# A change to a kernel

A Trainium2 kernel in raw Bass for eight cores. Each change is traced through the code before it is run; then its result is given, and at the end why.

## The inputs

From the reference program:

~~~python
D_MODEL = 1024
BATCH = 4
SEQ = 4096
DEPTH = 1
GLA_HEADS = 4
GLA_DK = D_MODEL // 2
GLA_DV = D_MODEL
GLA_HEAD_K = GLA_DK // GLA_HEADS
GLA_HEAD_V = GLA_DV // GLA_HEADS
GATE_RANK = 16
GATE_TAU = 16.0
CHUNK = 64
CONV_WIDTH = D_MODEL
CONV_K = 3
D_FF = 4 * D_MODEL
EPS = 1e-6
N_MOD = 6
SPLITS = [GLA_DK, GLA_DK, GLA_DV, GLA_DV, GATE_RANK,
          CONV_WIDTH, CONV_WIDTH, CONV_WIDTH, D_MODEL, D_MODEL]
IN_WIDTH = sum(SPLITS)
SPLIT_IDX = [int(s) for s in np.cumsum(SPLITS)[:-1]]
kernel_name = "hybrid_gla_shortconv_adaln_block"
def setup_inputs(seed: int = 0) -> dict:
    key = jax.random.key(seed)
    ks = jax.random.split(key, 20)
    L, D = DEPTH, D_MODEL
    nrm = lambda k, shape, s: jax.random.normal(k, shape, jnp.float32) * s
    return {
        "x": jax.random.normal(ks[0], (BATCH, SEQ, D), jnp.float32),
        "c": jax.random.normal(ks[1], (BATCH, D), jnp.float32),
        "w_ada": nrm(ks[2], (L, D, N_MOD * D), 0.2 * D ** -0.5),
        "b_ada": nrm(ks[3], (L, N_MOD * D), 0.02),
        "norm1_w": 1.0 + nrm(ks[4], (L, D), 0.02),
        "w_in": nrm(ks[5], (L, D, IN_WIDTH), D ** -0.5),
        "w_gate_up": nrm(ks[6], (L, GATE_RANK, GLA_DK), GATE_RANK ** -0.5),
        "b_gate": nrm(ks[7], (L, GLA_DK), 0.02),
        "gla_norm_w": 1.0 + nrm(ks[8], (L, GLA_HEAD_V), 0.02),
        "conv_w": nrm(ks[9], (L, CONV_K, CONV_WIDTH), CONV_K ** -0.5),
        "w_proj_a": nrm(ks[10], (L, GLA_DV, D), GLA_DV ** -0.5),
        "w_proj_b": nrm(ks[11], (L, CONV_WIDTH, D), CONV_WIDTH ** -0.5),
        "w_out": nrm(ks[12], (L, D, D), D ** -0.5),
        "norm2_w": 1.0 + nrm(ks[13], (L, D), 0.02),
        "w_mlp1": nrm(ks[14], (L, D, D_FF), D ** -0.5),
        "w_mlp2": nrm(ks[15], (L, D_FF, D), D_FF ** -0.5),
        "final_norm_w": 1.0 + nrm(ks[16], (D,), 0.02),
    }
~~~

## The kernel

This version passes the check below. Parts that the changes do not touch are left out, as marked.

~~~python
import numpy as np
from contextlib import ExitStack
import concourse.bass as bass
import concourse.mybir as mybir
from concourse.bass_utils import run_bass_kernel_spmd
F32 = mybir.dt.float32
BF16 = mybir.dt.bfloat16
AF = mybir.ActivationFunctionType
ALU = mybir.AluOpType
D = 1024
SUBS = (17, 15)
NTMP = 6
EPS = 1e-6
# ... lines 14 to 20 left out
class Ev:
    __slots__ = ("eng", "sem", "val", "know", "dma")
    def __init__(self, eng, sem, val, know, dma):
        self.eng, self.sem, self.val, self.know, self.dma = eng, sem, val, know, dma
class Prog:
# ... lines 26 to 34 left out
    def op(self, eng, fn, reads=(), writes=(), dma=None, cost=0.2):
        if isinstance(eng, str):
            eng, fn, cost = (eng,), (fn,), (cost,)
        self.ops.append((eng, fn, list(reads), list(writes), dma, cost))
    def schedule(self, sizes):
# ... lines 40 to 43 left out
        users, first = {}, [[] for _ in range(n)]
        touch = [[] for _ in range(n)]
        for i, (eng, fn, reads, writes, dma, cost) in enumerate(self.ops):
# ... lines 47 to 63 left out
            if dma is not None:
                if dma in sem_last:
                    preds[i].add(sem_last[dma])
                sem_last[dma] = i
# ... lines 68 to 79 left out
        def fit(i, oldest):
            t, got = 0.0, []
# ... lines 82 to 93 left out
        while len(order) < n:
            best = None
            for e in self.ENGS:
                cand = None
                for j, i in enumerate(todo[e][:WINDOW[e]]):
                    if left[i]:
                        continue
                    st, got = max(free[e], ready[i]), []
                    if first[i]:
                        t, got = fit(i, j == 0)
# ... lines 104 to 121 left out
            _, st, i, e, got = best
            engs, fn, reads, writes, dma, cost = self.ops[i]
# ... lines 124 to 126 left out
            cost = cost[engs.index(e)]
# ... lines 128 to 156 left out
    def emit_all(self, order):
        for i, c in order:
            engs, fns, reads, writes, dma, _ = self.ops[i]
            self.emit(engs[c], fns[c], reads, writes, dma)
    def emit(self, eng, fn, reads, writes, dma):
# ... lines 162 to 176 left out
        for ev in sorted(dict.fromkeys(deps), key=lambda ev: -ev.val):
            if kn.get(ev.sem, 0) >= ev.val:
                continue
            waits[ev.sem] = max(waits.get(ev.sem, 0), ev.val)
# ... lines 181 to 183 left out
        if fn is None:
            self.streams[eng].append((list(waits.items()), None, None, 0))
            return
        if is_dma:
            sem = dma
            self.dcnt[sem] = self.dcnt.get(sem, 0) + 16
            val = self.dcnt[sem]
            amt = 16
        else:
            sem = "E_" + eng
# ... lines 194 to 197 left out
        evk[sem] = val
        ev = Ev(eng, sem, val, evk, is_dma)
# ... lines 200 to 204 left out
        self.streams[eng].append((list(waits.items()), fn, sem, amt))
# ... lines 206 to 209 left out
class Buf:
    def __init__(self, nc, base, name, shape, dt, off):
        self.t = nc.alloc_sbuf_tensor_at(name, [128] + list(shape), dt, offset=base + off)
# ... lines 213 to 215 left out
    def k(self, *spans):
        out = []
        for a, n in (spans or ((0, self.n),)):
            lo, hi = self.off + a * self.es, self.off + (a + n) * self.es
            out += [("S", i) for i in range(lo // BLK, (hi + BLK - 1) // BLK)]
        return out
class Tile:
    def __init__(self, i, s0, n, prev):
        self.i, self.s0, self.n, self.w, self.prev = i, s0, n, 128 * n, prev
def tiles(widths, prev):
    out, s0 = [], 0
    for i, n in enumerate(widths):
        out.append(Tile(i, s0, n, prev))
# ... lines 229 to 235 stand in the diff
    for qd in range(4):
        p += [("w1", 2 * qd), ("w1", 2 * qd + 1), ("w2", 2 * qd), ("w2", 2 * qd + 1)]
    return p
def weave(*lists):
    tot = [max(sum(c for c, _ in l), 1e-9) for l in lists]
    pos = [0] * len(lists)
    done = [0.0] * len(lists)
    while any(pos[i] < len(l) for i, l in enumerate(lists)):
        i = min((i for i, l in enumerate(lists) if pos[i] < len(l)), key=lambda i: done[i] / tot[i])
# ... lines 245 to 248 left out
def build_nc():
# ... lines 250 to 254 left out
    W = {
# ... lines 256 to 268 left out
    with ExitStack() as es:
        def sb(name, shape, dt):
            return es.enter_context(nc.sbuf_tensor(name, shape, dt))
        wlr = sb("wlr", [128, 8, 128], BF16)
# ... lines 273 to 275 left out
        hTh = sb("hTh", [128, 8, 2], BF16)
        cst = sb("cst", [128, NCONST], F32)
        ident = sb("ident", [128, 128], BF16)
        ce = sb("ce", [128, 8], F32)
        cact = sb("cact", [128, 8], F32)
        cact_bf = sb("cact_bf", [128, 8], BF16)
        sh_bf = sb("sh_bf", [128, 8], BF16)
        modT = sb("modT", [128, 32], F32)
        a1T = sb("a1T", [128, 8], F32)
        a2T = sb("a2T", [128, 8], F32)
        ss = sb("ss", [128, 4], F32)
        lnv = sb("lnv", [128, 4], F32)
        rstd = sb("rstd", [128, 4], F32)
# ... lines 289 to 294 stand in the diff
        done1 = sb("done1", [128, 4], F32)
        nbg = sb("nbg", [128, 4], F32)
        base = (nc.sbuf_base + 63) // 64 * 64
        KB = 1024
        psf = [es.enter_context(nc.psum_tensor(f"psf{i}", [128, 512], F32)) for i in range(8)]
        psb = [p_[:, :].bitcast(BF16) for p_ in psf]
        views = {}
        def record(P, place, first):
            main = tiles((4, 4, 3, 3, 3) if first else (4, 4, 4, 3), False)
            past = [] if first else tiles((4, 4, 3, 3, 3), True)
            seq = past + main
            NS = SUBS[0 if first else 1]
            NT = len(main)
            NW = 4 if first else 5
            oA = NW * 8 * KB
            oB = oA + (34 if first else 32) * KB
            oD = oB + (68 if first else 64) * KB
            oE = oD + (34 if first else 32) * KB
            oF = oE + 8 * KB
            oT = oF + 14 * KB
            def B(name, shape, dt, off):
                if (name, first) not in views:
                    views[name, first] = Buf(nc, base, name + ("_a" if first else "_b"), shape, dt, off)
                return views[name, first]
            wsl = [B(f"wsl{i}", [4096], BF16, i * 8 * KB) for i in range(NW)]
            hT = [B(f"hT{t.i}", [8, t.w], BF16, oA + t.s0 * 2 * KB) for t in main]
            hTp = [B(f"hTp{t.i}", [8, t.w], BF16, oA + (16 + (t.i + 1) % 2 * 8) * KB) for t in past]
# ... lines 322 to 327 stand in the diff
            x1 = [B(f"x1_{i}", [1024], F32, oB + i * 4 * KB) for i in range(NS)]
            if first:
                w32q = B("w32q", [8, 512], F32, oB)
                w32k = B("w32k", [8, 512], F32, oB + 16 * KB)
                xb = B("xb", [4, 1024], F32, oB + 48 * KB)
                xnb = [B(f"xnb{i}", [4, 1024], BF16, oB + (32 + 8 * i) * KB) for i in range(2)]
                xns = {("m", i): xnb[j] for i, j in enumerate((0, 1, 0, 1, 1))}
                v0_off, vsel = oB + 24 * KB, 1
            else:
                xb = B("xb", [4, 1024], F32, oB + 32 * KB)
                xnb = [B(f"xnb{i}", [4, 1024], BF16, oB + o * KB) for i, o in enumerate((0, 8, 48, 56))]
# ... lines 339 to 342 left out
            kdT = [B(f"kdT{i}", [4, 512], BF16, oD + 12 * KB * i + 4 * KB) for i in range(2)]
            ke = [B(f"ke{i}", [4, 512], BF16, oD + 12 * KB * i + 8 * KB) for i in range(2)]
            v_sb = [B("v0", [4, 1024], BF16, v0_off), B("v1", [4, 1024], BF16, oD + 24 * KB)]
            xn32 = B("xn32", [1024], F32, oD)
# ... lines 347 to 349 left out
            kd32 = B("kd32", [4, 128], F32, oD + 14 * KB)
# ... lines 351 to 361 left out
            identf = B("identf", [128], F32, oF + 13 * KB)
# ... lines 363 to 371 left out
            def A(out, in_, func, r, w, **kw):
                P.op("act", lambda e: e.activation(out=out, in_=in_, func=func, **kw), r, w,
                     cost=0.19 + 0.00083 * size(in_) + (0.2 if "accum_out" in kw else 0.0))
            def V(fn, out, r, w, fixed=0.13, each=0.00109):
                P.op("dve", fn, r, w, cost=fixed + each * size(out))
            def Vtt(out, a, b, op, r, w):
                V(lambda e: e.tensor_tensor(out=out, in0=a, in1=b, op=op), out, r, w)
            def Vts(out, a, s1, s2, op0, op1, r, w):
                V(lambda e: e.tensor_scalar(out=out, in0=a, scalar1=s1, scalar2=s2, op0=op0, op1=op1), out, r, w, each=0.0008)
            def Vsmul(out, a, s, r, w):
                V(lambda e: e.tensor_scalar_mul(out=out, in0=a, scalar1=s), out, r, w, each=0.0008)
# ... lines 383 to 386 left out
            def Vstt(out, a, s, b, op0, op1, r, w, **kw):
                V(lambda e: e.scalar_tensor_tensor(out=out, in0=a, scalar=s, in1=b, op0=op0, op1=op1, **kw), out, r, w)
            def sumsq_of(j_, x_, acc, r, w):
                A(j_, x_, AF.Square, r, w, accum_out=acc)
            def AV(out, in_, r, w, scale=None, bias=None):
                kw = {} if scale is None else {"scale": scale}
                if bias is not None:
                    kw["bias"] = bias
                func = AF.Copy if bias is None else AF.Identity
                def av(e):
                    if scale is None:
                        return e.tensor_copy(out=out, in_=in_)
                    if bias is None:
                        return e.tensor_scalar_mul(out=out, in0=in_, scalar1=scale)
                    return e.tensor_scalar(out=out, in0=in_, scalar1=scale, scalar2=bias, op0=ALU.mult, op1=ALU.add)
                P.op(("act", "dve"), (lambda e: e.activation(out=out, in_=in_, func=func, **kw), av), r, w,
                     cost=(0.19 + 0.00083 * size(in_), 0.13 + 0.0008 * size(in_)))
            def Vcopy(out, a, r, w):
                V(lambda e: e.tensor_copy(out=out, in_=a), out, r, w, each=0.0008)
            def Vscan(out, d0, d1, r, w, initial=0.0):
                V(lambda e: e.tensor_tensor_scan(out=out, data0=d0, data1=d1, initial=initial, op0=ALU.mult, op1=ALU.add), out, r, w,
                  each=0.0022)
            def MM(mms, r, w):
                def fn(e):
                    ins = None
                    for (o, l, rh, st, sp_) in mms:
                        ins = e.matmul(out=o, lhsT=l, rhs=rh, start=st, stop=sp_)
                    return ins
                P.op("pe", fn, r, w, cost=0.05 + sum(max(0.027, 0.000418 * size(m[2]) * (4 if m[2].dtype == F32 else 1)) for m in mms))
            def TR(trs, r, w, idn=None):
                idn = ident if idn is None else idn
                def fn(e):
                    ins = None
                    for (o, i) in trs:
# ... lines 421 to 426 stand in the diff
                k = (kind, made[0]) + more
                return (0, [k]) if place is None else (place[k], None)
            def bank():
                b, k = where("ps")
                return psf[b], k or [("bank", b)], psb[b]
            def tmp():
                i, k = where("tmp")
                return tmps[i].t, k or tmps[i].k()
            def tmp2():
                i, k = where("tmp", 2)
                return tmp_pairs[i // 2].t, k or tmp_pairs[i // 2].k()
            plan_ = plan()
            wi = [0]
            wd = [0]
            def rec_load(j, after=()):
                name, i = plan_[j]
                if first and name in ("k", "q"):
# ... lines 444 to 450 stand in the diff
                for kc in range(8):
                    AV(wsl[j % NW].t[:, kc * 512:(kc + 1) * 512], w32.t[:, kc, :],
# ... lines 453 to 461 stand in the diff
            def done_w(n=1, after=()):
                for _ in range(n):
                    j = wd[0] + NW
                    wd[0] += 1
                    if j < len(plan_):
                        rec_load(j, after)
            def hbuf(T):
                return hTp[T.i] if T.prev else hT[T.i]
            cT = cst[:, C_CT:C_CT + 8]
            def xload(T, after=(), eng="sp"):
                src = x_prev if T.prev else x_cur
                for s in range(T.n):
                    P.op(eng, lambda e, s=s: e.dma_start(out=xb.t[:, s, :], in_=src[T.s0 + s]), list(after),
                         xb.k((s * 1024, 1024)), dma=(f"x{s}" if eng == "sp" else f"p{s}"), cost=1.9)
            P.op("sp", lambda e: e.dma_start(out=cst[:, :], in_=consts_d), [], ["cst"], dma="c0")
            xload(seq[0], eng="pool")
# ... lines 478 to 491 stand in the diff
                 identf.k(), identf.k())
            P.op("pool", lambda e: e.memset(cmask[:, :], 1.0), [], ["cmask"])
            P.op("pool", lambda e: e.affine_select(out=cmask[:, :], in_=cmask[:, :], pattern=[[1, 128]],
                                                   compare_op=ALU.is_ge, fill=0.0, base=0, channel_multiplier=-1),
                 ["cmask"], ["cmask"])
            P.op("pool", lambda e: e.memset(smask[:, :], 1.0), [], ["smask"])
            P.op("pool", lambda e: e.memset(wg6[:, :], 0.0), [], ["wg6"])
            if not first:
                P.op("pool", lambda e: e.memset(Bx.t[:, :, 0:1], 0.0), [], Bx.k())
            P.op("pool", lambda e: e.memset(done1[:, :], 1.0), [], ["done1"])
            for s in range(4):
                P.op("pool", lambda e, s=s: e.memset(smask[:, s * 128:s * 128 + 1], 0.0), ["smask"], ["smask"])
            A(ce[:, :], cT, AF.Exp, ["cst"], ["ce"], scale=-1.0)
            Vcopy(ident[:, :], identf.t[:, :], identf.k(), ["ident"])
            Vsadd(ce[:, :], ce[:, :], 1.0, ["ce"], ["ce"])
            P.op("dve", lambda e: e.reciprocal(out=ce[:, :], in_=ce[:, :]), ["ce"], ["ce"])
            Vtt(cact[:, :], ce[:, :], cT, ALU.mult, ["ce", "cst"], ["cact"])
            Vcopy(cact_bf[:, :], cact[:, :], ["cact"], ["cactbf"])
            Vsmul(nbg[:, :], cst[:, C_BG:C_BG + 4], -1.0, ["cst"], ["nbg"])
            WG = ["wg6"] + [("wg6", r) for r in (0, 16, 32, 64, 80, 96)]
            def ada(ci):
                wt, wk = use("ada", ci)
                fm = {0: 0, 1: 0, 2: 1, 3: 1, 6: 2, 7: 2, 8: 3, 9: 3}
                p_, pk, _ = bank()
                if ci in fm:
                    j0 = fm[ci] * 8 + (ci % 2) * 4
                    MM([(p_[:, jj:jj + 1], wt[:, kc, jj * 128:(jj + 1) * 128], cact_bf[:, kc:kc + 1], kc == 0, kc == 7)
                        for jj in range(4) for kc in range(8)], [wk, "cactbf"], pk + [("free", wk[1])])
                    Vtt(modT[:, j0:j0 + 4], p_[:, 0:4], cst[:, C_BADA + j0:C_BADA + j0 + 4], ALU.add,
                        pk + ["cst"], [("modT", j0)])
                else:
                    b_ = gb[0] if ci in (4, 5) else gb[1]
                    o = (ci % 2) * 512
                    MM([(p_[:, :], cbm.t[:, kc, :], wt[:, kc, :], kc == 0, kc == 7) for kc in range(8)], [wk] + cbm.k(), pk)
                    Vtt(b_.t[:, o:o + 512], p_[:, :], b_.t[:, o:o + 512], ALU.add, pk + b_.k((o, 512)), b_.k((o, 512)))
            def mod_finish(which):
                sc0, nw0, dst, key = (8, C_N1, a1T, "a1T") if which == 1 else (24, C_N2, a2T, "a2T")
                Vsadd(dst[:, :], modT[:, sc0:sc0 + 8], 1.0, [("modT", sc0), ("modT", sc0 + 4)], [key])
                Vtt(dst[:, :], dst[:, :], cst[:, nw0:nw0 + 8], ALU.mult, [key, "cst"], [key])
            def xn_of(T):
                return xns["p" if T.prev else "m", T.i]
            LNV = [("lnv", s_) for s_ in range(4)]
            RSTD = [("rstd", s_) for s_ in range(4)]
            def sq(T, s):
                if T.prev or T.i < 2:
                    j_, jk = junk.t[:, :], junk.k()
                else:
                    j_, jk = tmp()
                    j_ = j_[:, :].bitcast(BF16)
                sumsq_of(j_, xb.t[:, s, :], ss[:, s:s + 1], xb.k((s * 1024, 1024)), jk + [("ss", s)])
                if T in seq[0:2]:
                    A(lnv[:, s:s + 1], ss[:, s:s + 1], AF.Ln, [("ss", s)], [("lnv", s)], scale=1.0 / D, bias=EPS)
                    A(rstd[:, s:s + 1], lnv[:, s:s + 1], AF.Exp, [("lnv", s)], [("rstd", s)], scale=-0.5)
                elif s == T.n - 1:
                    A(lnv[:, 0:T.n], ss[:, 0:T.n], AF.Ln, [("ss", s_) for s_ in range(T.n)], LNV, scale=1.0 / D, bias=EPS)
                    A(rstd[:, 0:T.n], lnv[:, 0:T.n], AF.Exp, LNV, RSTD, scale=-0.5)
# ... lines 548 to 554 stand in the diff
                return [(0.01, lambda s=s: sq(T, s)) for s in range(T.n)]
            def xs_pieces(T):
                return [(0.01, lambda s=s: xscale(T, s)) for s in range(T.n)]
            def xnk(T):
                return xn_of(T).k((0, T.n * 1024))
            def tr_piece(T, kc):
# ... lines 561 to 580 stand in the diff
                return (1.73, f)
            e2p = {}
            lrp = {}
            def gate_pieces(T):
                w = T.w
                single = T is seq[0]
                def scan(g_):
                    gk = Bt.k((g_ * 512, w))
                    if T.prev:
# ... lines 590 to 593 left out
                def f(h):
                    p_, pk, _ = bank()
                    lr_, lk = lrp[0]
                    MM([(p_[:, 0:w], wg6[:, h * 128:(h + 1) * 128], lr_, True, True)], WG + lk, pk)
# ... lines 598 to 616 left out
                def piece(h):
                    def run():
                        f(h)
                        if h == 3 and not T.prev:
                            last()
                    return run
                return [(0.25, piece(h)) for h in range(4)]
            def weights(T):
                w = T.w
                if T is seq[0]:
                    for h in range(4):
                        e2, e2k = tmp()
                        A(e2[:, 0:w], Bx.t[:, h, 0:w], AF.Exp, Bx.k((h * 514, w)), e2k, scale=-1.0 / 16.0)
                        e2p[h] = (e2[:, 0:w], e2k)
                    return
                for h in (0, 2):
                    e2, e2k = tmp2()
                    A(e2[:, :, 0:w], Bx.t[:, h:h + 2, 0:w], AF.Exp, Bx.k((h * 514, 514 + w)), e2k, scale=-1.0 / 16.0)
# ... lines 635 to 649 stand in the diff
                def f():
                    _, pk, pb = bank()
                    TR([(pb[:, s * 128:(s + 1) * 128], kdT[par].t[:, h, s * 128:(s + 1) * 128]) for s in range(T.n)],
                       kdT[par].k((h * 512, T.w)), pk)
                    AV(ke[par].t[:, h, 0:T.w], pb[:, 0:T.w], pk, ke[par].k((h * 512, T.w)))
                return (0.25, f)
            mbank = {}
            def m_piece(T, h, n):
                xn, end = xn_of(T), T is past[-1]
                def f():
                    if n == 0:
                        if T.i == 0:
                            mbank[h] = bank()
                        p_, pk, _ = mbank[h]
                    else:
                        p_, pk, _ = bank()
                    MM([(p_[:, :], ke[0].t[:, h, s * 128:(s + 1) * 128], xn.t[:, s, n * 512:(n + 1) * 512],
                         s == 0 and (n == 1 or T.i == 0), s == T.n - 1 and (n == 1 or end)) for s in range(T.n)],
                       ke[0].k((h * 512, T.w)) + xnk(T) + (pk if n == 0 and T.i else []), pk)
                    mk = Mf.k((h * 512, 512))
                    bk = Mb.k((h * 1024 + n * 512, 512))
                    if n == 0:
                        if end:
                            AV(Mb.t[:, h, 0:512], p_[:, :], pk, bk)
                    elif T.i == 0:
                        AV(Mf.t[:, h, :], p_[:, :], pk, mk)
                    elif not end:
                        Vtt(Mf.t[:, h, :], Mf.t[:, h, :], p_[:, :], ALU.add, mk + pk, mk)
                    else:
                        Vtt(Mb.t[:, h, 512:1024], Mf.t[:, h, :], p_[:, :], ALU.add, mk + pk, bk)
                return (0.86, f)
            def special_front():
# ... lines 682 to 688 stand in the diff
                            ALU.mult, ALU.add, pk + ["a1T", ("modT", 0), ("modT", 4)], h32T.k((kc * 128, 128)))
# ... lines 690 to 696 stand in the diff
            for g in range(8):
                Vcopy(wlr[:, :, g * 16:(g + 1) * 16], wlrs.t[:, :, :], wlrs.k(), ["wlr"])
            part = [wgp[1][0][:, :].bitcast(BF16)[0:16, j * 512:(j + 1) * 512] for j in range(2)] + [
                wgp[2][0][:, :].bitcast(BF16)[0:16, 0:512]]
            pk_ = [wgp[1][1], wgp[1][1], wgp[2][1]]
            wf, wr = wgp[0][0][0:16, :], wgp[3][0][0:16, :]
            Vcopy(part[0], wf, wgp[0][1], pk_[0])
            Vtt(wr, wf, part[0], ALU.subtract, wgp[0][1] + pk_[0], wgp[3][1])
            Vcopy(part[1], wr, wgp[3][1], pk_[1])
            Vtt(part[2], wr, part[1], ALU.subtract, wgp[3][1] + pk_[1], pk_[2])
            for n, (row, j) in enumerate(((0, 0), (16, 1), (32, 2), (64, 0), (80, 1), (96, 0))):
                P.op("sp", lambda e, row=row, j=j: e.dma_start(out=wg6[row:row + 16, :], in_=part[j]), pk_[j] + ["wg6"],
                     [("wg6", row)], dma=f"g{n}")
            hold = []
            for kp in range(4):
                _, pk, pb = bank()
# ... lines 713 to 745 stand in the diff
            for T in past:
                i = T.i
                nx, nn = seq[i + 1], seq[i + 2]
                if i < 2:
                    done_w(1, xb.k())
                elif i == 2:
                    done_w(2, xb.k())
                tr = [tr_piece(nx, kc) for kc in range(8)]
# ... lines 754 to 767 stand in the diff
                    ms = ms[2:]
                if nx.prev:
                    weights(nx)
                run(ms)
                if i + 3 < len(past) + 2:
                    xload(seq[i + 3])
            wq, wqk = use("q", 0)
            wqk = cast("q") if first else [wqk]
            wv = [use("v", n) for n in range(2)]
            def q_piece(T, h):
                par, w, h_ = T.i % 2, T.w, hT[T.i]
                fine = first and T.i == 0
                w0 = 128 if fine else 0
                def f():
                    E1, E1k = tmp()
                    A(E1[:, 0:w], Bt.t[:, h, 0:w], AF.Exp, Bt.k((h * 512, w)), E1k, scale=-1.0 / 16.0)
                    p_, pk, _ = bank()
                    hs = slice(h * 128, (h + 1) * 128)
                    MM([(p_[:, w0:w], wq[:, kc, hs], h_.t[:, kc, w0:w], kc == 0, kc == 7) for kc in range(8)], wqk + h_.k(), pk)
                    if fine:
                        MM([(p_[:, 0:128], w32q.t[:, kc, hs], h32T.t[:, kc, :], kc == 0, kc == 7) for kc in range(8)],
                           w32q.k() + h32T.k(), pk)
                    Vstt(qdT[par].t[:, h, 0:w], p_[:, 0:w], 128.0 ** -0.5, E1[:, 0:w], ALU.mult, ALU.mult, pk + E1k,
                         qdT[par].k((h * 512, w)))
                    if fine:
                        Vstt(qd32.t[:, h, :], p_[:, 0:128], 128.0 ** -0.5, E1[:, 0:128], ALU.mult, ALU.mult, pk + E1k,
                             qd32.k((h * 128, 128)))
                return (1.73, f)
# ... lines 796 to 814 stand in the diff
            def v_piece(T, n, s):
                vb, h_ = v_of(T), hT[T.i]
                def f():
                    p_, pk, _ = bank()
                    wv_, wvk = wv[n]
                    MM([(p_[:, :], h_.t[:, kc, s * 128:(s + 1) * 128], wv_[:, kc, :], kc == 0, kc == 7) for kc in range(8)],
                       [wvk] + h_.k(), pk)
                    o = vb.t[:, s, n * 512:(n + 1) * 512]
                    vk = vb.k((s * 1024 + n * 512, 512))
                    AV(o, p_[:, :], pk, vk)
                return (1.73, f)
            def s0_pieces():
                def shw(n):
                    def f():
                        p_, pk, _ = bank()
                        MM([(p_[0:1, :], sh_bf[:, kc:kc + 1], wv[n][0][:, kc, :], kc == 0, kc == 7) for kc in range(8)],
                           ["shbf", wv[n][1]], pk)
# ... lines 832 to 838 left out
                def tr(kc):
                    def f():
                        _, pk, pb = bank()
                        TR([(pb[:, h * 128:(h + 1) * 128], Mb.t[:, h, kc * 128:(kc + 1) * 128]) for h in range(4)], Mb.k(), pk)
                        rd = pk + ["a1T"]
# ... lines 844 to 863 left out
            def gla_pieces(T):
                par = T.i % 2
# ... lines 866 to 909 left out
                def phaseO(s):
                    cs = slice(s * 128, (s + 1) * 128)
                    g = T.s0 + s
                    def f():
                        sc, Sb, o_ = scb[g % 2], S_bf[g % 2], on[g % 2]
# ... lines 915 to 925 left out
                        i0 = s * 4
                        for h in range(4):
                            po, pok = pos[h // 2]
                            A(o_.t[:, h, :], po[:, (h % 2) * 256:(h % 2 + 1) * 256], AF.Square, pok,
                              o_.k((h * 256, 256)) + [("sso", i0 + h)], accum_out=sso[:, i0 + h:i0 + h + 1])
                        A(lno[:, i0:i0 + 4], sso[:, i0:i0 + 4], AF.Ln, [("sso", i0 + h) for h in range(4)], [("lno", s)],
                          scale=1.0 / 256, bias=EPS)
                        A(rso[:, i0:i0 + 4], lno[:, i0:i0 + 4], AF.Exp, [("lno", s)], [("rso", s)], scale=-0.5)
                        st[s] = pos
                    return (1.0, f)
                def phaseN(s):
                    g = T.s0 + s
                    i0 = s * 4
                    def f():
                        o_ = on[g % 2]
                        for h in range(4):
# ... lines 942 to 951 stand in the diff
                    def f():
                        o_ = on[g % 2]
                        _, pk, pb = bank()
# ... lines 955 to 962 stand in the diff
                    out.append(phaseO(s))
                    if s < T.n - 1:
                        out += [phaseA(s + 1), phaseU(s + 1)]
                    out += [phaseN(s), phaseT(s)]
                return out
            def dense(T):
# ... lines 969 to 972 left out
                if T.i == 0:
                    if first:
# ... lines 975 to 1017 left out
            def conv_piece(m, T):
                w, h_ = T.w, hT[T.i]
# ... lines 1020 to 1077 left out
            for m in range(8):
                wg_, wgk = wgs[m // 4]
                for T in main:
                    w, h_, og = T.w, hT[T.i], ogT[T.i]
# ... lines 1082 to 1091 left out
            for m in range(8):
                wm, wmk = use("m", m)
                for T in main:
                    w, z = T.w, zT[T.i]
                    outs = []
                    for j, src in ((0, ogT[T.i]), (1, hT[T.i]), (2, cbuT[T.i]), (3, hT[T.i])):
# ... lines 1098 to 1100 left out
                        if j % 2:
                            r_, rk = tmp()
# ... lines 1103 to 1117 left out
            def add_x1(s, n, p_, pk, g_):
                t_, tk = tmp()
# ... lines 1120 to 1130 left out
            def o_sub(T, c):
# ... lines 1132 to 1138 left out
                xk = xn2.k((s % 7 * 1024, 1024))
# ... lines 1140 to 1142 left out
            def tr2(T):
                h_, w = hT[T.i], T.w
                if T.i == NT - 1:
                    flush()
                for kc in range(8):
                    _, pk, pb = bank()
# ... lines 1149 to 1151 left out
                    rd = pk + ["a2T", ("modT", 16), ("modT", 20)]
# ... lines 1153 to 1156 left out
            def w1_stage(qd, t):
                T = main[t]
                w, h_ = T.w, hT[t]
# ... lines 1160 to 1165 left out
                def piece(mb):
                    def f():
# ... lines 1168 to 1171 left out
                        r_, rk = tmp()
# ... lines 1173 to 1196 left out
            def last_subtile(a_):
                s, c, j = NS - 1, main[-1].n - 1, (NS - 1) % 4
                halves = []
                for n, parts in ((0, ((0, 512),)), (1, ((0, 256), (256, 256)))):
                    w_, wk = w2s[3][n]
                    for o, m in parts:
# ... lines 1203 to 1205 left out
                        xo, xk = x1[s].t[:, n * 512 + o:n * 512 + o + m], x1[s].k((n * 512 + o, m))
                        t_, tk = tmp()
# ... lines 1208 to 1280 left out
        for first in (True, False):
# ... lines 1282 to 1284 left out
            P = Prog()
# ... lines 1286 to 1289 left out
        S = {n: es.enter_context(nc.semaphore(n)) for n in sem_names}
        block = es.enter_context(nc.Block())
        def run_stream(eng_name):
            def body(e):
                def go(P):
                    for (waits, fn, sem, amt) in P.streams[eng_name]:
                        for (s_, v_) in waits:
                            e.wait_ge(S[s_], v_)
                        if fn is not None:
                            fn(e).then_inc(S[sem], amt)
# ... lines 1300 to 1312 left out
def kernel(x, c, w_ada, b_ada, norm1_w, w_in, w_gate_up, b_gate, gla_norm_w, conv_w,
# ... lines 1314 to 1320 left out
    pa, pb = f(w_proj_a)[0], f(w_proj_b)[0]
# ... lines 1322 to 1379 left out
~~~

## The check

Each version is built for the chip and then run in the instruction-level simulator with its race detector on. The run must end, and the outputs must be finite and agree with the reference within bounds. A version can fail by a data race, a semaphore race, a deadlock, NaN or inf, wrong values, a read of memory that it has not written, or a refusal by the build. The simulator fills memory that was never written with NaN and refuses most reads of bytes that still belong to an earlier tile.

## Change 1, to the kernel above

~~~diff
--- before.py
+++ after.py
@@ -229,7 +229,7 @@
         s0 += n
     return out
 def plan():
-    p = [("ada", i) for i in range(4)] + [("k", 0), ("q", 0), ("v", 0), ("v", 1)]
+    p = [("ada", i) for i in (2, 3, 0, 1)] + [("k", 0), ("q", 0), ("v", 0), ("v", 1)]
     for m in range(8):
         p += [("c", m), ("ada", 4 + m)]
     p += [("g", 0), ("g", 1)] + [("m", m) for m in range(8)] + [("o", 0), ("o", 1)]
@@ -289,6 +289,8 @@
         sso = sb("sso", [128, 16], F32)
         lno = sb("lno", [128, 16], F32)
         rso = sb("rso", [128, 16], F32)
+        shb = ce
+        xh = lno[:, 0:8].bitcast(BF16).rearrange("p (k j) -> p k j", j=2)
         ks = sb("ks", [128, 4], F32)
         ksp = sb("ksp", [128, 20], F32)
         dec = [sb(f"dec{i}", [128, 16], F32) for i in range(2)]
@@ -322,6 +324,7 @@
             Mb = B("Mb", [4, 1024], BF16, oA + 16 * KB)
             MT = B("MT", [8, 512], BF16, oA + 24 * KB)
             h32T = B("h32T", [8, 128], F32, oA + 8 * KB)
+            hTs = B("hTs", [8, 512], BF16, oA + 16 * KB)
             junk = B("junk", [1024], BF16, oA + 12 * KB)
             ogT = [B(f"ogT{t.i}", [8, t.w], BF16, oB + t.s0 * 4 * KB) for t in main]
             cbuT = [B(f"cbuT{t.i}", [8, t.w], BF16, oB + (t.s0 * 4 + t.n * 2) * KB) for t in main]
@@ -421,6 +424,8 @@
                         ins = e.transpose(out=o, in_=i, identity=idn[:, :])
                     return ins
                 P.op("pe", fn, list(r) + ["ident"], w, cost=0.05 + 0.056 * len(trs))
+            T0 = seq[0]
+            SH = [("modT", 0), ("modT", 4)]
             made = [0]
             def where(kind, *more):
                 made[0] += 1
@@ -444,7 +449,7 @@
                     return
                 n = 3072 if name == "c" else 4096
                 src, dst = W[name][i], wsl[j % NW].t[:, 0:n]
-                P.op("pool", lambda e: e.dma_start(out=dst, in_=src), list(after), [("w", j % NW)], dma=f"w{j % NW}", cost=6.1 * n / 4096)
+                P.op("pool", lambda e: e.dma_start(out=dst, in_=src), list(after), [("w", j % NW)], dma=f"w{j % NW}", cost=5.8 * n / 4096)
             def cast(name):
                 j, w32 = (4, w32k) if name == "k" else (5, w32q)
                 keys = [("w", j % NW)] + [("cast", name, kc) for kc in range(8)]
@@ -453,9 +458,8 @@
                        w32.k((kc * 512, 512)) + [("free", j % NW)], [keys[1 + kc]])
                 return keys
             def use(name, i):
-                j = wi[0]
+                j = plan_.index((name, i))
                 wi[0] += 1
-                assert plan_[j] == (name, i), (plan_[j], name, i)
                 n = 3072 if name == "c" else 4096
                 kc = {"c": 24, "m": 32}.get(name, 8)
                 return wsl[j % NW].t[:, 0:n].rearrange("p (k c) -> p k c", k=kc), ("w", j % NW)
@@ -478,14 +482,19 @@
             wgp = [tmp() for _ in range(4)]
             P.op("sp", lambda e: e.dma_start(out=wgp[0][0][0:16, :], in_=wga_d), [], wgp[0][1], dma="c1")
             P.op("pool", lambda e: e.dma_start(out=wlrs.t[:, :, :].rearrange("p k c -> p (k c)"), in_=wlr_d), [], wlrs.k(), dma="c7")
-            for j in range(4):
-                rec_load(j)
+            def load32(dst, name, sem):
+                P.op("pool", lambda e: e.dma_start(out=dst.t[:, :, :].rearrange("p k c -> p (k c)"), in_=W[name][0]),
+                     [], dst.k(), dma=sem, cost=5.2)
+            rec_load(0)
+            rec_load(1)
             if first:
-                for dst, name, sem in ((w32k, "k", "c6"), (w32q, "q", "c5")):
-                    P.op("pool", lambda e, dst=dst, name=name: e.dma_start(
-                        out=dst.t[:, :, :].rearrange("p k c -> p (k c)"), in_=W[name][0]), [], dst.k(), dma=sem, cost=6.1)
+                load32(w32k, "k", "c6")
             else:
                 rec_load(4)
+            rec_load(2)
+            rec_load(3)
+            if first:
+                load32(w32q, "q", "c5")
             P.op("pool", lambda e: e.memset(identf.t[:, :], 0.0), [], identf.k())
             P.op("pool", lambda e: e.affine_select(out=identf.t[:, :], in_=identf.t[:, :], pattern=[[-1, 128]],
                                                    compare_op=ALU.not_equal, fill=1.0, base=0, channel_multiplier=1),
@@ -548,7 +557,7 @@
             def xscale(T, s):
                 xn = xn_of(T)
                 xk = xb.k((s * 1024, 1024))
-                Vsmul(xn.t[:, s, :], xb.t[:, s, :], rstd[:, s:s + 1], xk + [("rstd", s)], xn.k((s * 1024, 1024)))
+                AV(xn.t[:, s, :], xb.t[:, s, :], xk + [("rstd", s)], xn.k((s * 1024, 1024)), scale=rstd[:, s:s + 1])
                 if first and T is main[0] and s == 0:
                     Vsmul(xn32.t[:, :], xb.t[:, 0, :], rstd[:, 0:1], xk + [("rstd", s)], xn32.k())
             def sq_pieces(T):
@@ -561,20 +570,32 @@
                 xn, h_ = xn_of(T), hbuf(T)
                 def f():
                     _, pk, pb = bank()
-                    TR([(pb[:, s * 128:(s + 1) * 128], xn.t[:, s, kc * 128:(kc + 1) * 128]) for s in range(T.n)], xnk(T), pk)
-                    rd = pk + ["a1T", ("modT", 0), ("modT", 4)]
-                    AV(h_.t[:, kc, :], pb[:, 0:T.w], rd, h_.k((kc * T.w, T.w)), scale=a1T[:, kc:kc + 1], bias=modT[:, kc:kc + 1])
+                    TR([(pb[:, s * 128:(s + 1) * 128], xn.t[:, s, kc * 128:(kc + 1) * 128]) for s in range(T.n)],
+                       xnk(T) + (SH if T is T0 else []), pk)
+                    hk = h_.k((kc * T.w, T.w))
+                    if T.prev:
+                        AV(h_.t[:, kc, :], pb[:, 0:T.w], pk + ["a1T"], hk, scale=a1T[:, kc:kc + 1])
+                    else:
+                        AV(h_.t[:, kc, :], pb[:, 0:T.w], pk + ["a1T"] + SH, hk, scale=a1T[:, kc:kc + 1], bias=modT[:, kc:kc + 1])
                 return (0.25, f)
-            def lr_piece(T):
+            def lr_mm(h_, w):
+                p_, pk, _ = bank()
+                MM([(p_[:, 0:w], wlr[:, kc, :], h_.t[:, kc, :], kc == 0, kc == 7) for kc in range(8)], ["wlr"] + h_.k(), pk)
+                return p_, pk
+            def lr_piece(T, got=None):
                 h_, w = hbuf(T), T.w
                 def f():
-                    p_, pk, _ = bank()
-                    MM([(p_[:, 0:w], wlr[:, kc, :], h_.t[:, kc, :], kc == 0, kc == 7) for kc in range(8)], ["wlr"] + h_.k(), pk)
+                    p_, pk = got or lr_mm(h_, w)
                     lt, lk = tmp()
                     r_, rk = tmp()
                     R = lt[:, :].bitcast(BF16)[:, 0:w]
-                    AV(R, p_[:, 0:w], pk, lk)
-                    Vtt(r_[64:128, 0:w], p_[64:128, 0:w], R[64:128, :], ALU.subtract, pk + lk, rk)
+                    if got or T.prev:
+                        AV(R, p_[:, 0:w], pk + ["ce"], lk, scale=1.0, bias=shb[:, 4:5])
+                        Vstt(r_[64:128, 0:w], p_[64:128, 0:w], shb[64:128, 4:5], R[64:128, :], ALU.add, ALU.subtract,
+                             pk + lk + ["ce"], rk)
+                    else:
+                        AV(R, p_[:, 0:w], pk, lk)
+                        Vtt(r_[64:128, 0:w], p_[64:128, 0:w], R[64:128, :], ALU.subtract, pk + lk, rk)
                     Vcopy(R[64:128, :], r_[64:128, 0:w], rk, lk)
                     Vtt(R[96:128, :], r_[96:128, 0:w], R[96:128, :], ALU.subtract, rk + lk, lk)
                     lrp[0] = (R, lk)
@@ -635,15 +656,18 @@
                     e2p[h] = (e2[:, 0, 0:w], e2k)
                     e2p[h + 1] = (e2[:, 1, 0:w], e2k)
             wk_, wkk = None, None
-            def kprev(T, h):
+            def k_mm(h_, h, w0, w):
+                p_, pk, _ = bank()
+                MM([(p_[:, w0:w], wk_[:, kc, h * 128:(h + 1) * 128], h_.t[:, kc, w0:w], kc == 0, kc == 7) for kc in range(8)],
+                   wkk + h_.k(), pk)
+                return p_, pk
+            def kprev(T, h, got=None):
                 h_, w = hbuf(T), T.w
                 def f():
-                    p_, pk, _ = bank()
-                    MM([(p_[:, 0:w], wk_[:, kc, h * 128:(h + 1) * 128], h_.t[:, kc, :], kc == 0, kc == 7) for kc in range(8)],
-                       wkk + h_.k(), pk)
+                    p_, pk = got or k_mm(h_, h, 0, w)
                     e2, e2k = e2p[h]
                     i = T.i * 4 + h
-                    Vstt(kdT[0].t[:, h, 0:w], p_[:, 0:w], 1.0, e2, ALU.mult, ALU.mult, pk + e2k,
+                    Vstt(kdT[0].t[:, h, 0:w], p_[:, 0:w], shb[:, h:h + 1], e2, ALU.add, ALU.mult, pk + e2k + ["ce"],
                          kdT[0].k((h * 512, w)) + [("ksp", T.i)], accum_out=ksp[:, i:i + 1])
                 return (1.73, f)
             def ktr(par, h, T):
@@ -682,7 +706,7 @@
                 for half in range(2):
                     p_, pk, _ = bank()
                     TR([(p_[:, j * 128:(j + 1) * 128], xn32.t[:, (half * 4 + j) * 128:(half * 4 + j + 1) * 128]) for j in range(4)],
-                       xn32.k() + identf.k(), pk, idn=identf.t)
+                       xn32.k() + identf.k() + SH, pk, idn=identf.t)
                     for j in range(4):
                         kc = half * 4 + j
                         Vts(h32T.t[:, kc, :], p_[:, j * 128:(j + 1) * 128], a1T[:, kc:kc + 1], modT[:, kc:kc + 1],
@@ -690,7 +714,6 @@
             def run(ps):
                 for _, f in ps:
                     f()
-            T0 = seq[0]
             for s in range(T0.n):
                 sq(T0, s)
                 xscale(T0, s)
@@ -713,33 +736,50 @@
                 TR([(pb[:, j * 512 + s * 128:j * 512 + (s + 1) * 128], xn_of(T0).t[:, s, (kp * 2 + j) * 128:(kp * 2 + j + 1) * 128])
                     for j in range(2) for s in range(T0.n)], xnk(T0), pk)
                 hold.append((pb, pk))
-            for ci in range(4):
-                ada(ci)
+            ada(2)
+            ada(3)
+            mod_finish(1)
+            hs = hTs if first else hTp[0]
+            for kc in range(8):
+                pb, pk = hold[kc // 2]
+                o = pb[:, kc % 2 * 512:kc % 2 * 512 + T0.w]
+                wr = hs.k((kc * T0.w, T0.w))
+                if kc // 2 % 2:
+                    Vsmul(hs.t[:, kc, :], o, a1T[:, kc:kc + 1], pk + ["a1T"], wr)
+                else:
+                    A(hs.t[:, kc, :], o, AF.Copy, pk + ["a1T"], wr, scale=a1T[:, kc:kc + 1])
+            if not first:
+                for kp, (pb, pk) in enumerate(hold):
+                    Vcopy(xh[:, 2 * kp:2 * kp + 2, :], pb[:, :].rearrange("p (j c) -> p j c", j=2)[:, :, 0:2], pk, [("lno", 0), ("lno", 1)])
+            lr0 = lr_mm(hs, T0.w)
+            wk_, wkk = use("k", 0)
+            wkk = [wkk]
+            if first:
+                wkk = cast("k")
+            k0 = [k_mm(hs, h, 128 if first else 0, T0.w) for h in range(4)]
+            ada(0)
+            ada(1)
             if first:
                 done_w(4)
                 xload(seq[1], eng="pool")
             else:
                 xload(seq[1], after=[("w", 3)])
-            mod_finish(1)
-            h0 = hbuf(T0)
-            for kc in range(8):
-                pb, pk = hold[kc // 2]
-                o = pb[:, kc % 2 * 512:kc % 2 * 512 + T0.w]
-                rd = pk + ["a1T", ("modT", 0), ("modT", 4)]
-                wr = h0.k((kc * T0.w, T0.w))
-                if kc // 2 % 2:
-                    Vts(h0.t[:, kc, :], o, a1T[:, kc:kc + 1], modT[:, kc:kc + 1], ALU.mult, ALU.add, rd, wr)
-                else:
-                    A(h0.t[:, kc, :], o, AF.Identity, rd, wr, scale=a1T[:, kc:kc + 1], bias=modT[:, kc:kc + 1])
-            run([lr_piece(T0)])
+            Vcopy(sh_bf[:, :], modT[:, 0:8], SH, ["shbf"])
+            p_, pk, _ = bank()
+            MM([(p_[:, 4:5], wlr[:, kc, :], sh_bf[:, kc:kc + 1], kc == 0, kc == 7) for kc in range(8)]
+               + [(p_[:, h:h + 1], wk_[:, kc, h * 128:(h + 1) * 128], sh_bf[:, kc:kc + 1], kc == 0, kc == 7)
+                  for h in range(4) for kc in range(8)], ["wlr", "shbf"] + wkk, pk)
+            Vcopy(shb[:, 0:5], p_[:, 0:5], pk, ["ce"])
+            run([lr_piece(T0, lr0)])
             run(gate_pieces(T0))
-            wk_, wkk = use("k", 0)
-            wkk = [wkk]
             if first:
-                wkk = cast("k")
                 special_front()
+                run([tr_piece(T0, kc) for kc in range(8)])
             else:
-                Vcopy(sh_bf[:, :], modT[:, 0:8], [("modT", 0), ("modT", 4)], ["shbf"])
+                for j in range(2):
+                    t_, tk = tmp()
+                    Vtt(t_[:, 0:8].unsqueeze(2), xh[:, :, 1 - j:2 - j], a1T[:, :].unsqueeze(2), ALU.mult, [("lno", 0), ("lno", 1), "a1T"], tk)
+                    Vtt(hTh[:, :, j:j + 1], t_[:, 0:8].unsqueeze(2), modT[:, 0:8].unsqueeze(2), ALU.add, tk + SH, ["hTh"])
                 weights(T0)
                 run(sum([[a, b] for a, b in zip(sq_pieces(seq[1]), xs_pieces(seq[1]))], []))
                 xload(seq[2])
@@ -754,14 +794,12 @@
                 kt = [ktr(0, h, T) for h in range(4)]
                 ms = [m_piece(T, h, n) for h in range(4) for n in range(2)]
                 gs = gate_pieces(nx)
-                ks_ = [kprev(T, h) for h in range(4)]
+                ks_ = [kprev(T, h, k0[h] if T is T0 else None) for h in range(4)]
                 norm = sq_pieces(nn) + (xs_pieces(nn) if nn.i == 0 or nn.prev else [])
                 if i:
                     run(tr + [lr_piece(nx)] + norm + gs[0:2] + ks_[0:2] + gs[2:4] + ks_[2:4])
                 else:
                     run(ks_)
-                    for j in range(2):
-                        Vcopy(hTh[:, :, j:j + 1], h0.t[:, :, 1 - j:2 - j], h0.k(), ["hTh"])
                 run(kt)
                 if i == 0:
                     run(ms[0:2] + tr + [lr_piece(nx)] + norm + gs)
@@ -796,19 +834,22 @@
             def k_piece(T, h):
                 par, w, h_ = T.i % 2, T.w, hT[T.i]
                 fine = first and T.i == 0
-                w0 = 128 if fine else 0
                 def f():
                     e2, e2k = tmp()
                     A(e2[:, 0:w], Bt.t[:, h, 0:w], AF.Exp, Bt.k((h * 512, w)), e2k, scale=1.0 / 16.0)
-                    p_, pk, _ = bank()
+                    kd = kdT[par]
+                    if not fine:
+                        p_, pk = k_mm(h_, h, 0, w)
+                        Vtt(kd.t[:, h, 0:w], p_[:, 0:w], e2[:, 0:w], ALU.mult, pk + e2k, kd.k((h * 512, w)))
+                        return
+                    p_, pk = k0[h]
                     hs = slice(h * 128, (h + 1) * 128)
-                    MM([(p_[:, w0:w], wk_[:, kc, hs], h_.t[:, kc, w0:w], kc == 0, kc == 7) for kc in range(8)], wkk + h_.k(), pk)
-                    if fine:
-                        MM([(p_[:, 0:128], w32k.t[:, kc, hs], h32T.t[:, kc, :], kc == 0, kc == 7) for kc in range(8)],
-                           w32k.k() + h32T.k(), pk)
-                    Vtt(kdT[par].t[:, h, 0:w], p_[:, 0:w], e2[:, 0:w], ALU.mult, pk + e2k, kdT[par].k((h * 512, w)))
-                    if fine:
-                        Vtt(kd32.t[:, h, :], p_[:, 0:128], e2[:, 0:128], ALU.mult, pk + e2k, kd32.k((h * 128, 128)))
+                    MM([(p_[:, 0:128], w32k.t[:, kc, hs], h32T.t[:, kc, :], kc == 0, kc == 7) for kc in range(8)],
+                       w32k.k() + h32T.k() + pk, pk)
+                    Vtt(kd32.t[:, h, :], p_[:, 0:128], e2[:, 0:128], ALU.mult, pk + e2k, kd32.k((h * 128, 128)))
+                    Vtt(kd.t[:, h, 0:128], p_[:, 0:128], e2[:, 0:128], ALU.mult, pk + e2k, kd.k((h * 512, 128)))
+                    Vstt(kd.t[:, h, 128:w], p_[:, 128:w], shb[:, h:h + 1], e2[:, 128:w], ALU.add, ALU.mult,
+                         pk + e2k + ["ce"], kd.k((h * 512 + 128, w - 128)))
                 return (1.73, f)
             def v_of(T):
                 return v_sb[(T.i + vsel) % 2]
@@ -942,10 +983,7 @@
                             po, pok = st[s][h // 2]
                             src = po[:, (h % 2) * 256:(h % 2 + 1) * 256]
                             rd, wr = pok + [("rso", s)], o_.k((h * 256, 256))
-                            if h < 2:
-                                A(o_.t[:, h, :], src, AF.Copy, rd, wr, scale=rso[:, i0 + h:i0 + h + 1])
-                            else:
-                                Vsmul(o_.t[:, h, :], src, rso[:, i0 + h:i0 + h + 1], rd, wr)
+                            AV(o_.t[:, h, :], src, rd, wr, scale=rso[:, i0 + h:i0 + h + 1])
                     return (2.0, f)
                 def phaseT(s):
                     g = T.s0 + s
@@ -955,8 +993,8 @@
                         TR([(pb[:, kc * 128:(kc + 1) * 128], o_.t[:, kc // 2, (kc % 2) * 128:(kc % 2) * 128 + 128]) for kc in range(8)],
                            o_.k(), pk)
                         og = ogT[T.i]
-                        Vcopy(og.t[:, :, s * 128:(s + 1) * 128], pb[:, :].rearrange("p (k c) -> p k c", k=8), pk,
-                              [x for kc in range(8) for x in og.k((kc * T.w + s * 128, 128))])
+                        AV(og.t[:, :, s * 128:(s + 1) * 128], pb[:, :].rearrange("p (k c) -> p k c", k=8), pk,
+                           [x for kc in range(8) for x in og.k((kc * T.w + s * 128, 128))])
                     return (1.0, f)
                 out = [phaseA(0), phaseU(0)]
                 for s in range(T.n):
~~~

### Trace

Step 1. The hunks in order.
- `plan()` now begins ada 2, 3, 0, 1.
- `shb` names `ce`, and `xh` names `lno[:, 0:8]` seen as bf16.
- `hTs` is 8 KB at oA+16 KB.
- `T0` and `SH` are defined early.
- A load cost changes, and `use` finds its slot by `plan_.index`.
- Initial loads are reordered through `load32`.
- `xscale` goes through `AV`.
- `tr_piece` drops the bias for past tiles.
- `lr_mm` and `lr_piece(T, got)` add `shb[:, 4:5]`.
- `k_mm` is new and `kprev` adds `shb[:, h:h+1]`.
- The fp32 transpose reads `SH`.
- The front computes `lr0` and `k0` from an unshifted `hs`, then the shift products.
- `hTh` comes from `xh`.
- `k_piece` continues in the bank of `k0[h]`.
- `phaseN` and `phaseT` use `AV`.

Step 2. Weight slots, with NW=4. Plan entries 0 to 3 (ada 2, 3, 0, 1) take slots 0 to 3, k is entry 4 in slot 0, and q is entry 5 in slot 1. Does the cast of k overwrite live ada weights? `cast` reads `("free", j % NW)`, which is `("free", 0)`. `ada(2)` uses entry 0, and its matmul writes `("free", wk[1])`, again `("free", 0)`. It is recorded before `cast("k")`. For q, `ada(3)` writes `("free", 1)`. `done_w(4)` then names entries 4 to 7: k and q return at once, and v 0 and v 1 go to slots 2 and 3, whose readers `ada(0)` and `ada(1)` are recorded just above. The load writes `("w", 2)`, which those matmuls read.

Step 3. With NW=5, k is entry 4 in slot 4, loaded by `rec_load(4)`. The first `done_w(1)` loads entry 5 (q) into slot 0, after `ada(2)`. The second loads v 0 into slot 1, and `done_w(2)` loads entries 7 and 8 into slots 2 and 3. Slot 4 is untouched while k is needed there. `plan_.index` needs unique pairs: ada 0 to 11, c, g, m, o, w1 and w2 each have distinct numbers. The removed assert guarded only the order.

Step 4. Modulation columns. `ada(2)` gives j0 = 8 and `ada(3)` gives j0 = 12. `mod_finish(1)` reads `("modT", 8)` and `("modT", 12)`, so a1T is complete before ada 0 and 1. Those write columns 0 and 4, exactly the keys in `SH`. `sh_bf` is copied with reads `SH`.

Step 5. Algebra of the split. `hs` is a1·xn, so k = hs·W + sh·W. The shift matmul puts the wlr product in column 4 and the heads in columns 0 to 3, each column's eight matmuls finishing before the next starts. By the Trainium skill's PSUM page a later start clears bits and not data, so finished columns survive. `Vcopy(shb[:, 0:5], ...)` writes key "ce".
Is `ce` still needed? Its last reader in the prologue is the `cact` product, recorded earlier with "ce" as a read. The new copy is ordered behind it.

Step 6. Is the shift added exactly once everywhere?
- Past tiles: `tr_piece` uses scale only, `lr_piece` takes the `T.prev` branch, and `kprev` adds `shb`.
- First tile of the first program: `got` is set, so lr adds it, and `k_piece` adds it on columns 128:512. Columns 0:128 come from `h32T`, which already contains modT.
- Later main tiles: `tr_piece` has the bias, and lr and k do not add. `q_piece` and `v_piece` read `hT`, which `run([tr_piece(T0, kc) ...])` now writes for T0.

No double or missing term.

Step 7. Bank of `k0[h]` in the first program. The early write is `p_[:, 128:512]`. Later eight fp32 matmuls write `p_[:, 0:128]`, the first with start. This clears bits across the whole bank, but nothing accumulates on 128:512 afterwards, and a read returns the data. The fp32 group lists `pk` as read and write, keeping the tenure alive. All 512 columns are written before `kd` reads.

Step 8. Can the banks run out? Four `hold` banks are read by `hs`, which needs a1T, needing one short bank for each ada. After `hs` (and `xh` in the second program), those four are free. Then lr0 takes one and k0 four, leaving three. Ada 0, ada 1 and the shift product take one each, and each is drained by one DVE op. `lr_piece` frees lr0. Gates and transposes use short tenures among four. In the second program `mbank` takes four, but its matmuls need `ke`, which follows `kprev`, so k0 is draining head by head. In the first, the state work needs `kdT`, hence `k_piece`. No cycle appears in printed lines; `fit` and the piece order inside `dense` are left out.

Step 9. `hTs` spans oA+16 to 24 KB. In the first program `hT[0]` ends at 8 KB, `h32T` is 8 to 12, `junk` 12 to 14, and `hT[2]` starts at 16. `hTs` has readers only in `lr_mm` and `k_mm`, both listing `h_.k()`, so the overwrite by `hT[2]` is ordered through the block keys. In the second, `hs` is `hTp[0]` at oA+24 KB, the same buffer as before.

Step 10. `xh`: 8 fp32 words make 16 bf16 elements, viewed 8 by 2. For kp=0 it fills k=0,1; for kp=3, k=6,7; columns 0:2 of each 512 half. Keys `("lno", 0)` and `("lno", 1)` cover lno columns 0:8, matching the `i0 = s * 4` writers. `hTh[..., j]` takes xh column 1-j, multiplies by a1T and adds modT. This is the old value, without `h0`. Shapes are [128,8,1] on each operand, and the tmp is SBUF.

Step 11. Operand legality. `AV(R, ..., scale=1.0, bias=shb[:, 4:5])` is Identity on ACT, or a mult/add with an immediate and a pointer on DVE. The Vstt on `r_[64:128]` takes one PSUM tensor, `R` and `shb`, all starting at partition 64, and computes (p+sh)-R. wlr repeats the 16 columns eight times, so column 4 is filled on all 128 partitions. `kprev` likewise has one PSUM tensor.

Step 12. Two engines reading one bank. `hs` evacuation gives banks 0 and 2 to ACT, and `Vcopy(xh...)` reads them on DVE; `phaseN` now may put h=0 on ACT and h=1 on DVE, both in `pos[0]`. The PSUM page says even reads against reads collide. Every such op lists `pk`. Whether `emit` orders two reads of a bank key is in lines 162 to 176, left out; the printed lines neither show it nor refute it. This stays the open risk.

Step 13. `AV` in `xscale` and `phaseT`: Copy with a pointer scale, and a plain strided copy of bf16 out of PSUM. Both engines may read PSUM at bf16, and the outputs are SBUF. The `xscale` keys are unchanged, including `("rstd", s)`.

Step 14. Scope and names. `k_mm` reads `wk_` and `wkk`, assigned by `record` before the `k0` list. The wlr copies precede `lr0`. Inner `hs` slices are local to their functions. The bf16 rounding of the shift is comparable to the earlier rounding of h.

Step 15. Weighing. No certain fault was found. The riskiest access is the ACT and DVE sharing of a bank in `phaseN` and `xh`, which would be a data race if bank reads were not ordered. The second is the long-held `k0` banks, closed by the `pk` that the ops of `k_piece` list. The forecast is a pass, with a race as the main alternative.

Verdict before the run: it passes the check (chance of passing: 76 in 100).

### Result

The version failed with a data race.

~~~text
PsumBankConflict: PSUM bank conflict (core 0): DVE READ(psf6) and the earlier Activation READ(psf6) both use PSUM bank 6, partitions 0-31, and nothing orders them: the earlier instruction is Activation instruction #105 and engine DVE is only synchronized with Activation instructions through #102.
Prior Instruction I-16730 : ACT Activation out=[dt.bfloat16@on0_a_122_set+256:[[1024, 128], [1, 256]]] in=[dt.float32@psf6_set+256:[[512, 128], [1, 256]], 0, dt.float32@rso_set+1:[[16, 128], [1, 1]], 0] func=ActivationFunctionType.Copy  update:S[E_act]++1
Current Instruction I-20234 : DVE TensorScalarPtr out=[dt.bfloat16@on0_a_122_set:[[1024, 128], [1, 256]]] in=[dt.float32@psf6_set:[[512, 128], [1, 256]], dt.float32@rso_set:[[16, 128], [1, 1]]] op0=AluOpType.mult reverse0=False op1=AluOpType.bypass reverse1=False apply_transpose=False is_tensor_scalar_addr=False is_scalar_tensor_tensor=False is_tensor_tensor_scan=False negate_second_output=False  update:S[E_dve]++1
~~~

## Trying a fix

Step 12 found this: in `phaseN` the per-head `AV` put head 1 on Activation (`on0+256`, `rso+1`, instruction #105) and head 0 on DVE, both reading psf6. DVE is synchronized only through #102. The `Vcopy(xh...)` behind an Activation evacuation has the same slip.

~~~diff
--- before.py
+++ after.py
@@ -751,5 +751,10 @@
             if not first:
                 for kp, (pb, pk) in enumerate(hold):
-                    Vcopy(xh[:, 2 * kp:2 * kp + 2, :], pb[:, :].rearrange("p (j c) -> p j c", j=2)[:, :, 0:2], pk, [("lno", 0), ("lno", 1)])
+                    xh_o = xh[:, 2 * kp:2 * kp + 2, :]
+                    xh_i = pb[:, :].rearrange("p (j c) -> p j c", j=2)[:, :, 0:2]
+                    if kp % 2:
+                        Vcopy(xh_o, xh_i, pk, [("lno", 0), ("lno", 1)])
+                    else:
+                        A(xh_o, xh_i, AF.Copy, pk, [("lno", 0), ("lno", 1)])
             lr0 = lr_mm(hs, T0.w)
             wk_, wkk = use("k", 0)
@@ -984,5 +989,8 @@
                             src = po[:, (h % 2) * 256:(h % 2 + 1) * 256]
                             rd, wr = pok + [("rso", s)], o_.k((h * 256, 256))
-                            AV(o_.t[:, h, :], src, rd, wr, scale=rso[:, i0 + h:i0 + h + 1])
+                            if h < 2:
+                                A(o_.t[:, h, :], src, AF.Copy, rd, wr, scale=rso[:, i0 + h:i0 + h + 1])
+                            else:
+                                Vsmul(o_.t[:, h, :], src, rso[:, i0 + h:i0 + h + 1], rd, wr)
                     return (2.0, f)
                 def phaseT(s):
~~~

Heads 0 and 1 share one bank and go to Activation; heads 2 and 3 share the other and go to DVE, behind Activation's squares through `rso`. Each `hold` bank now has one reading engine, and the `lno` write keys order the copies. No storage is added. The main risks are a changed schedule and a further conflict in left-out lines or in the second program, which the first report may have hidden. Chance of passing: 77 in 100.

The patched version passed the check.

The pass bears out the cure of the `phaseN` conflict; the patched version was not run on a chip. The `xh` hunk was not tested alone, so its need rests on the printed reads of `hold`. That the `lno` keys order its copies rests on left-out lines of `emit`. Given up is the free engine choice in `phaseN`; `AV` stays in `xscale` and `phaseT`. No further such pair shows in the printed lines.

## Why change 1 failed

The deciding rule is on the Trainium skill's PSUM page: two engines on one bank and quadrant collide, reads included. It measured PSUM_COLLISION and wrong data for a ScalarE read against a VectorE read, so a chip would be harmed whenever these overlap. Before the change, the split `if h < 2` matched `st[s][h // 2]`, one engine per bank, and `hTh` was copied from `h0` in SBUF, not from the `hold` banks.

The trace in hindsight. Step 12 had the right places and both pairs, then stopped: "Every such op lists `pk`" and "the printed lines neither show it nor refute it". Step 15 turned that into "No certain fault was found".

It was left open that a shared read key might order the readers. The report settles that it does not: both ops list `pok` as a read, and nothing orders them. The printed code pointed that way: the removed `if h < 2` kept each bank on one engine, and so does the `hs` loop with `kc // 2 % 2`.

Step 12 also named only `pos[0]`; heads 2 and 3 in `pos[1]` had the same freedom (not run as a conflict). The engines came out swapped from its example. Step 13 cleared `AV` in `phaseT` for legality, and it is sound there, with one read of its bank. The recounted slots, columns and offsets of steps 2, 3, 9 and 10 hold.

To carry over. When a change lets a scheduler choose the engine per op, or adds a reader on another engine, list all readers of each PSUM bank and quadrant and find the dependency that orders those on different engines. A key that both only read should not be taken for one.
